# A change to a kernel

A Trainium2 kernel in Tile. Each change is traced through the code before it is run; then its result is given, and at the end why.

## The inputs

From the reference program:

~~~python
D_MODEL = 1024
BATCH = 1
SEQ = 512
DEPTH = 2
N_EVEN = (DEPTH + 1) // 2
N_ODD = DEPTH // 2
NORM_EPS = 1e-6
SSD_HEAD_DIM = 64
SSD_HEADS = 16
SSD_GROUPS = 2
SSD_HEADS_PER_GROUP = SSD_HEADS // SSD_GROUPS
SSD_STATE = 128
SSD_CHUNK = 128
CONV_WIDTH = 4
D_SSM = SSD_HEADS * SSD_HEAD_DIM
CONV_DIM = D_SSM + 2 * SSD_GROUPS * SSD_STATE
GLA_HEADS = 4
GLA_KEY_DIM = D_MODEL // 2
GLA_VAL_DIM = D_MODEL
GLA_HEAD_K = GLA_KEY_DIM // GLA_HEADS
GLA_HEAD_V = GLA_VAL_DIM // GLA_HEADS
GLA_GATE_RANK = 16
GLA_GATE_NORM = 16.0
GLA_CHUNK = 64
IN_SIZES = (D_SSM, CONV_DIM, SSD_HEADS, GLA_KEY_DIM, GLA_KEY_DIM, GLA_VAL_DIM, GLA_VAL_DIM, GLA_GATE_RANK)
IN_COLS = sum(IN_SIZES)
MIX_WIDTH = D_SSM + GLA_VAL_DIM
MLA_HEADS = 16
MLA_NOPE = 64
MLA_ROPE = 32
MLA_V = 64
MLA_Q_RANK = 384
MLA_KV_RANK = 256
ROPE_THETA = 10000.0
ATTN_BLOCK = 128
FFN_HIDDEN = -(-(8 * D_MODEL) // (3 * 256)) * 256
kernel_name = 'hybrid_ssd_gla_mla_trunk'
~~~

The reference program's inputs, by name, type and shape:

~~~text
x: float32 [1, 512, 1024]
mix_norm_even: float32 [1, 1024]
w_in_even: float32 [1, 1024, 5664]
conv_w: float32 [1, 4, 1536]
conv_b: float32 [1, 1536]
dt_bias: float32 [1, 16]
a_log: float32 [1, 16]
d_skip: float32 [1, 16]
ssd_norm: float32 [1, 1024]
gla_gk_w2: float32 [1, 16, 512]
gla_gk_b: float32 [1, 512]
gla_norm: float32 [1, 256]
w_out_even: float32 [1, 2048, 1024]
mix_norm_odd: float32 [1, 1024]
w_dqkv: float32 [1, 1024, 672]
q_lora_norm: float32 [1, 384]
w_uq: float32 [1, 384, 1536]
kv_lora_norm: float32 [1, 256]
w_ukv: float32 [1, 256, 2048]
q_nope_norm: float32 [1, 64]
q_rope_norm: float32 [1, 32]
k_nope_norm: float32 [1, 64]
k_rope_norm: float32 [1, 32]
w_o_mla: float32 [1, 1024, 1024]
ffn_norm: float32 [2, 1024]
w_gate: float32 [2, 1024, 2816]
w_up: float32 [2, 1024, 2816]
w_down: float32 [2, 2816, 1024]
~~~

## The kernel

This version passes the check below. Parts that the changes do not touch are left out, as marked.

~~~python
from contextlib import ExitStack
import concourse.bass as bass
import concourse.tile as tile
from concourse import mybir
from concourse.masks import make_identity
from concourse._compat import with_exitstack
F32 = mybir.dt.float32
F32R = mybir.dt.float32r
I32 = mybir.dt.int32
AF = mybir.ActivationFunctionType
ALU = mybir.AluOpType
AX = mybir.AxisListType
PSUM = bass.MemoryType.PSUM
DRAM = bass.MemoryType.DRAM
P = 128
T = 512
D = 1024
KD = 8
HID = 2816
KH = HID // P
EPS = 1e-6
AHEAD = 200
PV = {}
_n = 0
for _name, _cols in (
    ("n_even", 8), ("n_odd", 8), ("n_ffn", 16), ("ssd_norm", 8), ("gla_norm", 2),
    ("conv_w", 48), ("conv_b", 12), ("d_skip", 8), ("gk_b", 4), ("q_lora", 3),
    ("kv_lora", 2), ("q_gain", 1), ("k_gain", 1),
):
    PV[_name] = _n
    _n += _cols
NPV = _n
@with_exitstack
def kernel_body(ctx: ExitStack, tc: tile.TileContext, A, yT, stop=99):
    nc = tc.nc
    V, S, G, E = nc.vector, nc.scalar, nc.gpsimd, nc.tensor
    const = ctx.enter_context(tc.tile_pool(name="const", bufs=1))
    res = ctx.enter_context(tc.tile_pool(name="res", bufs=1))
    wp = ctx.enter_context(tc.tile_pool(name="wp", bufs=3))
    pacc = ctx.enter_context(tc.tile_pool(name="pacc", bufs=5, space=PSUM))
    paux = ctx.enter_context(tc.tile_pool(name="paux", bufs=3, space=PSUM))
    dpool = ctx.enter_context(tc.tile_pool(name="dpool", bufs=1, space=DRAM))
    cnt = [0]
    def nm(s):
        cnt[0] += 1
        return f"{s}_{cnt[0]}"
    def acc():
        return pacc.tile([P, T], F32, tag="acc", name=nm("acc"))
    def aux():
        return paux.tile([P, T], F32, tag="aux", name=nm("aux"))
    X = []
    for c in range(KD):
        t = res.tile([P, T], F32, tag=f"x{c}", name=f"x{c}")
        nc.sync.dma_start(t, A["xT"][c * P:(c + 1) * P, :])
        X.append(t)
    pv = const.tile([P, NPV], F32, name="pv")
    nc.scalar.dma_start(pv, A["pv"])
    def col(name, i=0, lo=0, hi=P):
        j = PV[name] + i
        return pv[lo:hi, j:j + 1]
    ident = const.tile([P, P], F32, name="ident")
    make_identity(nc, ident)
    ones = const.tile([P, 32], F32, name="ones")
    G.memset(ones, 1.0)
    sel = const.tile([P, 4, P], F32, name="sel")
# ... lines 66 to 68 left out
    tri = const.tile([P, P], F32, name="tri")
# ... lines 70 to 72 left out
    tri_i = const.tile([P, P], I32, name="tri_i")
# ... lines 74 to 76 left out
    def split(raw_ap, th, tl, bufs, pool):
        hi = pool.tile([P, T], F32R, tag=th, name=nm(th), bufs=bufs)
        lo = pool.tile([P, T], F32R, tag=tl, name=nm(tl), bufs=bufs)
        S.copy(hi, raw_ap)
        V.tensor_tensor(lo, raw_ap, hi.bitcast(F32), ALU.subtract)
        return hi, lo
    def weight(src, kc, m):
        with tc.high_priority(offset=AHEAD):
            return weight_now(src, kc, m)
    def weight_now(src, kc, m):
        raw = wp.tile([P, KD * P], F32, tag="wraw", name=nm("wraw"), bufs=2)
        r = raw[:, :kc * m]
        nc.sync.dma_start(r.rearrange("p (k m) -> p k m", k=kc), src)
        hi = wp.tile([P, KD * P], F32R, tag="whi", name=nm("whi"))
        lo = wp.tile([P, KD * P], F32R, tag="wlo", name=nm("wlo"))
        S.copy(hi[:, :kc * m], r)
        V.tensor_tensor(lo[:, :kc * m], r, hi.bitcast(F32)[:, :kc * m], ALU.subtract)
        return (hi[:, :kc * m].rearrange("p (k m) -> p k m", k=kc),
                lo[:, :kc * m].rearrange("p (k m) -> p k m", k=kc))
    def mm3(out, ah, al, bh, bl, first, last):
        E.matmul(out, ah, bh, start=first, stop=False)
        E.matmul(out, ah, bl, start=False, stop=False)
        E.matmul(out, al, bh, start=False, stop=last)
    def dense(ps, w, xs):
        n = len(xs)
        for k, (xh, xl) in enumerate(xs):
            mm3(ps, w[0][:, k, :], w[1][:, k, :], xh, xl, k == 0, k == n - 1)
    def rsqrt(pool, m, shape, tag):
        h = pool.tile(shape, I32, tag=tag + "i", name=nm(tag + "i"), bufs=1)
        y = pool.tile(shape, F32, tag=tag + "y", name=nm(tag + "y"), bufs=1)
        t = pool.tile(shape, F32, tag=tag + "t", name=nm(tag + "t"), bufs=1)
        V.tensor_scalar(h, m.bitcast(I32), 1, None, ALU.logical_shift_right)
        V.tensor_scalar(y.bitcast(I32), h, -1.0, float(0x5F3759DF), ALU.mult, ALU.add)
        for _ in range(3):
            V.tensor_tensor(t, y, y, ALU.mult)
            V.scalar_tensor_tensor(t, m, -0.5, t, ALU.mult, ALU.mult)
            V.scalar_tensor_tensor(y, t, 1.5, y, ALU.add, ALU.mult)
        return y
    def rstd(ssq, n, pool, tag):
        ps = aux()
        for c in range(4):
            E.matmul(ps[32 * c:32 * c + 32, :P], ones, ssq[:, c * P:(c + 1) * P],
                     start=True, stop=True)
        m = const.tile([P, P], F32, tag="rs_m", name=nm("rs_m"))
        V.tensor_scalar(m, ps[:, :P], 1.0 / n, EPS, ALU.mult, ALU.add)
        y = rsqrt(const, m, [P, P], "rs")
        pb = aux()
        for c in range(4):
            E.matmul(pb[:, c * P:(c + 1) * P], sel[:, c, :], y, start=True, stop=True)
        R = pool.tile([P, T], F32, tag=tag, name=nm(tag), bufs=1)
        S.copy(R, pb)
        return R
    class Norm:
        def __init__(self, gain, off, pool=res):
            self.gain, self.off, self.pool = gain, off, pool
            self.parts = []
            self.ssq = None
        def add(self, c):
            x = X[c]
            hi = self.pool.tile([P, T], F32R, tag=f"xh{c}", name=nm("xh"))
            lo = self.pool.tile([P, T], F32R, tag=f"xl{c}", name=nm("xl"))
            g = col(self.gain, self.off + c)
            S.activation(hi, x, AF.Copy, scale=g)
            V.scalar_tensor_tensor(lo, x, g, hi.bitcast(F32), ALU.mult, ALU.subtract)
            self.parts.append((hi, lo))
            sq = res.tile([P, T], F32, tag="sq", name=nm("sq"), bufs=2)
            S.activation(sq, x, AF.Square)
            if self.ssq is None:
                self.ssq = sq
            else:
                s2 = res.tile([P, T], F32, tag="ssq", name=nm("ssq"), bufs=2)
                V.tensor_tensor(s2, self.ssq, sq, ALU.add)
                self.ssq = s2
        def done(self):
            self.R = rstd(self.ssq, D, res, "R")
            return self.R
    def tok_scalar(R):
        ps = aux()
        for c in range(4):
            E.transpose(ps[:, c * P:(c + 1) * P], R[:, c * P:(c + 1) * P], ident)
        r = const.tile([P, 4], F32, tag="rtok", name=nm("rtok"))
        V.tensor_copy(r, ps.rearrange("p (c x) -> p c x", c=4)[:, :, 0])
        return r
    def gate(pool, tag, ps, R, bufs):
        h = pool.tile([P, T], F32, tag="cva", name=nm(tag + "h"), bufs=2)
        V.scalar_tensor_tensor(h, ps, 0.5, R, ALU.mult, ALU.mult)
        t = pool.tile([P, T], F32, tag="cvt", name=nm(tag + "t"), bufs=2)
        S.activation(t, h, AF.Tanh)
        g = pool.tile([P, T], F32, tag=tag, name=nm(tag), bufs=bufs)
        V.scalar_tensor_tensor(g, t, 1.0, h, ALU.add, ALU.mult)
        return g
# ... lines 168 to 170 left out
    R = nrm.done()
    xp = nrm.parts
    def out_round(r, parts, nxt=None):
        for m2 in range(4):
            w = weight(A["w_out"][r, m2], 4, 256)
            for j in range(2):
                m = 2 * m2 + j
                ps = acc()
                dense(ps, (w[0][:, :, j * P:(j + 1) * P], w[1][:, :, j * P:(j + 1) * P]), parts)
                V.tensor_tensor(X[m], X[m], ps, ALU.add)
                if nxt is not None:
                    nxt.add(m)
    ffn_norm = Norm("n_ffn", 0)
    mixp = tc.tile_pool(name="mixp", bufs=8)
    mix = mixp.__enter__()
    def to_parts(src):
        return split(src, "mxh", "mxl", 5, mix)
    with tc.tile_pool(name="gkp", bufs=1) as gkp:
        rtok = tok_scalar(R)
        w = weight(A["w_dtgk"], KD, 48)
        ps = acc()
        dense(ps[:48], w, xp)
        dg = gkp.tile([48, T], F32, name="dg")
        V.tensor_tensor(dg, ps[:48], R[:48], ALU.mult)
        w2 = gkp.tile([48, T], F32, name="w2")
        nc.scalar.dma_start(w2[32:48, :], A["gk_w2"])
        dtb = gkp.tile([P, 16], F32, name="dtb")
        nc.scalar.dma_start(dtb, A["dt_bias"].partition_broadcast(P))
        alog = gkp.tile([P, 16], F32, name="alog")
        nc.scalar.dma_start(alog, A["a_log"].partition_broadcast(P))
        rmask = gkp.tile([P, T], F32, name="rmask")
        G.memset(rmask, 1.0)
        G.memset(rmask.rearrange("p (c j) -> p c j", c=8)[:, :, 0:1], 0.0)
        gcum = gkp.tile([P, 4, T], F32, name="gcum")
        with tc.tile_pool(name="gkt", bufs=1) as gkt:
            ga = gkt.tile([P, 4, T], F32, name="ga")
            gm = gkt.tile([P, 4, T], F32, name="gm")
            for h in range(4):
                ps = aux()
                E.matmul(ps, w2[32:48, h * P:(h + 1) * P], dg[32:48, :], start=True, stop=True)
                S.activation(ga[:, h, :], ps, AF.Abs, bias=col("gk_b", h))
                V.tensor_scalar(gm[:, h, :], ps, col("gk_b", h), 0.0, ALU.add, ALU.min)
            ge = gkt.tile([P, 4, T], F32, name="ge")
            S.activation(ge, ga, AF.Exp, scale=-1.0)
            S.activation(ga, ge, AF.Ln, bias=1.0)
            V.tensor_tensor(gm, gm, ga, ALU.subtract)
            for h in range(4):
                V.tensor_tensor_scan(gcum[:, h, :], rmask, gm[:, h, :], 0.0, ALU.mult, ALU.add)
        ps = aux()
        for c in range(4):
            E.transpose(ps[:, 16 * c:16 * c + 16], dg[0:16, c * P:(c + 1) * P], ident[0:16, 0:16])
        dr = gkp.tile([P, 4, 16], F32, name="dr")
        V.tensor_tensor(dr, ps[:, :64].rearrange("p (c h) -> p c h", c=4),
                        dtb.unsqueeze(1).to_broadcast([P, 4, 16]), ALU.add)
        da = gkp.tile([P, 4, 16], F32, name="da")
        S.activation(da, dr, AF.Abs)
        S.activation(da, da, AF.Exp, scale=-1.0)
        db = gkp.tile([P, 4, 16], F32, name="db")
        V.tensor_scalar(db, da, 2.0, None, ALU.add)
        V.reciprocal(db, db)
        V.tensor_tensor(da, da, db, ALU.mult)
        V.tensor_tensor(db, da, da, ALU.mult)
        dp = gkp.tile([P, 4, 16], F32, name="dp")
        V.tensor_scalar(dp, db, 1.0 / 15, None, ALU.mult)
        for n in (13, 11, 9, 7, 5, 3):
            V.scalar_tensor_tensor(dp, dp, 1.0 / n, db, ALU.add, ALU.mult)
        V.scalar_tensor_tensor(dp, dp, 1.0, da, ALU.add, ALU.mult)
        V.tensor_scalar(dr, dr, 0.0, None, ALU.max)
        dt = gkp.tile([P, 4, 16], F32, name="dt")
        V.scalar_tensor_tensor(dt, dp, 2.0, dr, ALU.mult, ALU.add)
        av = gkp.tile([P, 16], F32, name="av")
        S.activation(av, alog, AF.Exp)
        at = gkp.tile([P, 4, 16], F32, name="at")
        V.scalar_tensor_tensor(at, dt, -1.0, av.unsqueeze(1).to_broadcast([P, 4, 16]),
                               ALU.mult, ALU.mult)
        ps = aux()
        for c in range(4):
            E.matmul(ps[:16, c * P:(c + 1) * P], at[:, c, :], tri, start=True, stop=True)
        acf = gkp.tile([16, T], F32, name="acf")
        V.tensor_copy(acf, ps[:16])
        acd = dpool.tile([16, T], F32, name="acd")
        nc.sync.dma_start(acd, acf)
        ps = aux()
        for c in range(4):
            E.transpose(ps[:, 16 * c:16 * c + 16], acf[:, c * P:(c + 1) * P], ident[0:16, 0:16])
        act = gkp.tile([P, 4, 16], F32, name="act")
        V.tensor_copy(act, ps[:, :64].rearrange("p (c h) -> p c h", c=4))
        with tc.tile_pool(name="ssd", bufs=2) as sp:
            cw = sp.tile([P, 60], F32, name="cw", bufs=1)
            j = PV["conv_w"]
            V.tensor_scalar(cw, pv[:, j:j + 60], 0.5, None, ALU.mult)
            def conv(i, tag, bufs):
                w = weight(A["w_xbc"][i], KD, P)
                ps = acc()
                dense(ps, w, xp)
                xpad = sp.tile([P, T + 3], F32, tag="xpad", name=nm("xpad"))
                G.memset(xpad[:, 0:3], 0.0)
                V.tensor_tensor(xpad[:, 3:], ps, R, ALU.mult)
                a = sp.tile([P, T], F32, tag="cva", name=nm("cva"))
                S.activation(a, xpad[:, 3:], AF.Identity, bias=cw[:, 48 + i:49 + i],
                             scale=cw[:, 36 + i:37 + i])
                for k in range(3):
                    V.scalar_tensor_tensor(a, xpad[:, k:k + T], cw[:, 12 * k + i:12 * k + i + 1], a,
                                           ALU.mult, ALU.add)
                t = sp.tile([P, T], F32, tag="cvt", name=nm("cvt"))
                S.activation(t, a, AF.Tanh)
                o = sp.tile([P, T], F32, tag=tag, name=nm(tag), bufs=bufs)
                V.scalar_tensor_tensor(o, t, 1.0, a, ALU.add, ALU.mult)
                return o
            def group(g):
                bT = conv(8 + g, "bT", 1)
                cT = conv(10 + g, "cT", 2)
                ps = aux()
                for c in range(4):
                    E.matmul(ps[:, c * P:(c + 1) * P], bT[:, c * P:(c + 1) * P],
                             cT[:, c * P:(c + 1) * P], start=True, stop=True)
                cb = sp.tile([P, 4, P], F32, tag="cb", name=nm("cb"))
                V.tensor_tensor(cb, ps.rearrange("p (c l) -> p c l", c=4),
                                tri.unsqueeze(1).to_broadcast([P, 4, P]), ALU.mult)
                ps = aux()
                for c in range(3):
                    E.transpose(ps[:, c * P:(c + 1) * P], bT[:, c * P:(c + 1) * P], ident)
                btok = sp.tile([P, 3, P], F32, tag="btok", name=nm("btok"))
                S.copy(btok, ps[:, :3 * P].rearrange("p (c l) -> p c l", c=3))
                return cb, cT, btok
            def z_gate(f):
                w = weight(A["w_z"][f], KD, P)
                ps = acc()
                dense(ps, w, xp)
                return gate(sp, "z", ps, R, 2)
            def core(f, xs, zg, cb, cT, btok):
                acb = sp.tile([P, 2, T], F32, tag="acb", name=nm("acb"))
                nc.sync.dma_start(acb, acd[2 * f:2 * f + 2, :].partition_broadcast(P))
                last = acb.rearrange("p h (c l) -> p c h l", c=4)[:, :, :, P - 1]
                te = sp.tile([P, 3, 2], F32, tag="te", name=nm("te"))
                V.tensor_tensor(te, last[:, 0:3, :], act[:, 0:3, 2 * f:2 * f + 2], ALU.subtract)
                S.activation(te, te, AF.Exp)
                cd = sp.tile([P, 2, 2], F32, tag="cd", name=nm("cd"))
                S.activation(cd, last[:, 1:3, :], AF.Exp)
                mt = sp.tile([P, 2, 4, P], F32, tag="mt", name=nm("mt"))
                for h in range(2):
                    for c in range(4):
                        V.tensor_scalar(mt[:, h, c, :], acb[:, h, c * P:(c + 1) * P],
                                        act[:, c, 2 * f + h:2 * f + h + 1], 0.0,
                                        ALU.subtract, ALU.min)
                S.activation(mt, mt, AF.Exp)
                for h in range(2):
                    V.tensor_tensor(mt[:, h], mt[:, h], cb, ALU.mult)
                ea = sp.tile([P, 3 * P], F32, tag="ea", name=nm("ea"))
                for h in range(2):
                    S.activation(ea[64 * h:64 * h + 64, :], acb[64 * h:64 * h + 64, h, P:], AF.Exp)
                ps = aux()
                for c in range(4):
                    E.transpose(ps[:, c * P:(c + 1) * P], xs[:, c * P:(c + 1) * P], ident)
                xdt = sp.tile([P, 4, 2, 64], F32, tag="xdt", name=nm("xdt"))
                V.tensor_tensor(xdt, ps.rearrange("p (c h e) -> p c h e", c=4, h=2),
                                dt[:, :, 2 * f:2 * f + 2].unsqueeze(3).to_broadcast([P, 4, 2, 64]),
                                ALU.mult)
                xde = sp.tile([P, 3, 2, 64], F32, tag="xde", name=nm("xde"), bufs=1)
                V.tensor_tensor(xde, xdt[:, 0:3], te.unsqueeze(3).to_broadcast([P, 3, 2, 64]),
                                ALU.mult)
                pst = aux()
                for c in range(3):
                    E.matmul(pst[:, c * P:(c + 1) * P], btok[:, c, :],
                             xde[:, c].rearrange("p h e -> p (h e)"), start=True, stop=True)
                hs = sp.tile([P, 3, P], F32, tag="hs", name=nm("hs"), bufs=1)
                S.copy(hs[:, 0, :], pst[:, 0:P])
                for c in (1, 2):
                    for h in range(2):
                        V.scalar_tensor_tensor(hs[:, c, 64 * h:64 * h + 64],
                                               hs[:, c - 1, 64 * h:64 * h + 64],
                                               cd[:, c - 1, h:h + 1],
                                               pst[:, c * P + 64 * h:c * P + 64 * h + 64],
                                               ALU.mult, ALU.add)
                pd = aux()
                for c in range(4):
                    for h in range(2):
                        E.matmul(pd[64 * h:64 * h + 64, c * P:(c + 1) * P], xdt[:, c, h, :],
                                 mt[:, h, c, :], start=True, stop=True)
                po = aux()
                for c in range(3):
                    E.matmul(po[:, c * P:(c + 1) * P], hs[:, c, :], cT[:, (c + 1) * P:(c + 2) * P],
                             start=True, stop=True)
                y = sp.tile([P, T], F32, tag="y", name=nm("y"), bufs=5)
                V.scalar_tensor_tensor(y, xs, col("d_skip", f), pd, ALU.mult, ALU.add)
                V.tensor_tensor(ea, po[:, :3 * P], ea, ALU.mult)
                V.tensor_tensor(y[:, P:], y[:, P:], ea, ALU.add)
                V.tensor_tensor(y, y, zg, ALU.mult)
                return y
            def group_norm(g, ys, ssq):
                Rg = rstd(ssq, 512, sp, "Rg")
                parts = []
                for j, y in enumerate(ys):
                    V.scalar_tensor_tensor(y, y, col("ssd_norm", 4 * g + j), Rg, ALU.mult, ALU.mult)
                    parts.append(to_parts(y))
                return parts
            rounds = []
            for f in range(8):
                g = f // 4
                if f % 4 == 0:
                    bc = group(g)
                    ys, ssq = [], None
                xs = conv(f, "xs", 3)
                zg = z_gate(f)
                if f == 4:
                    out_round(0, rounds[0])
                y = core(f, xs, zg, *bc)
                ys.append(y)
                sq = res.tile([P, T], F32, tag="sq", name=nm("ysq"), bufs=2)
                S.activation(sq, y, AF.Square)
                if ssq is not None:
                    V.tensor_tensor(sq, ssq, sq, ALU.add)
                ssq = sq
                if f % 4 == 3:
                    rounds.append(group_norm(g, ys, ssq))
        with tc.tile_pool(name="gla", bufs=2) as gp:
            scb = []
            for j in range(2):
                t = gp.tile([P, 4, P], F32, name=f"sc{j}", bufs=1)
                G.memset(t, 0.0)
                scb.append(t)
            def inner(h, after_dense=None):
                gc = gcum[:, h, :]
                gc8 = gc.rearrange("p (c j) -> p c j", c=8)
                el = gp.tile([P, 8], F32, tag="el", name=nm("el"))
                S.activation(el, gc8[:, :, 63], AF.Exp, scale=1.0 / 16)
                el2 = el.rearrange("p (r two) -> p r two", two=2)
                w = weight(A["w_q"][h], KD, P)
                ps = acc()
                dense(ps, w, xp)
                e1 = gp.tile([P, T], F32, tag="e1", name=nm("e1"))
                S.activation(e1, gc, AF.Exp, scale=1.0 / 16)
                qd = gp.tile([P, T], F32, tag="qd", name=nm("qd"))
                V.scalar_tensor_tensor(qd, ps, P ** -0.5, R, ALU.mult, ALU.mult)
                V.tensor_tensor(qd, qd, e1, ALU.mult)
                qp = gp.tile([P, 4, 2, 64], F32, tag="qp", name=nm("qp"))
                qd4 = qd.rearrange("p (r two j) -> p r two j", r=4, two=2)
                S.copy(qp[:, :, 0, :], qd4[:, :, 0, :])
                V.tensor_tensor(qp[:, :, 1, :], qd4[:, :, 1, :],
                                el2[:, :, 0:1].to_broadcast([P, 4, 64]), ALU.mult)
                w = weight(A["w_k"][h], KD, P)
                ps = acc()
                dense(ps, w, xp)
                kr = gp.tile([P, T], F32, tag="kr", name=nm("kr"))
                V.tensor_tensor(kr, ps, R, ALU.mult)
                e2 = gp.tile([P, T], F32, tag="e1", name=nm("e1"))
                S.activation(e2, gc, AF.Exp, scale=-1.0 / 16)
                ki = gp.tile([P, T], F32, tag="ki", name=nm("ki"))
                V.tensor_tensor(ki, kr, e2, ALU.mult)
                e3 = gp.tile([P, T], F32, tag="e1", name=nm("e3"))
                V.tensor_tensor(e3.rearrange("p (c j) -> p c j", c=8),
                                gc8[:, :, 63:64].to_broadcast([P, 8, 64]), gc8, ALU.subtract)
                S.activation(e3, e3, AF.Exp, scale=1.0 / 16)
                ke = kr
                V.tensor_tensor(ke, kr, e3, ALU.mult)
                kp = gp.tile([P, 4, 2, 64], F32, tag="kp", name=nm("kp"))
                ke4 = ke.rearrange("p (r two j) -> p r two j", r=4, two=2)
                V.tensor_tensor(kp[:, :, 0, :], ke4[:, :, 0, :],
                                el2[:, :, 1:2].to_broadcast([P, 4, 64]), ALU.mult)
                S.copy(kp[:, :, 1, :], ke4[:, :, 1, :])
                wv = [weight(A["w_v"][h, j], 4, 256) for j in range(2)]
                v = gp.tile([P, 4, 256], F32, tag="v", name=nm("v"))
                for i in range(4):
                    ps = acc()
                    for k in range(KD):
                        wh, wl = wv[k // 4]
                        xh, xl = xp[k]
                        mm3(ps[:, :256], xh[:, i * P:(i + 1) * P], xl[:, i * P:(i + 1) * P],
                            wh[:, k % 4, :], wl[:, k % 4, :], k == 0, k == KD - 1)
                    S.activation(v[:, i, :], ps[:, :256], AF.Copy, scale=rtok[:, i:i + 1])
                if after_dense is not None:
                    after_dense()
                ps = aux()
                for r in range(4):
                    a, b, d = r * P, r * P + 64, r * P + P
                    E.matmul(ps[0:64, a:b], ki[:, a:b], qd[:, a:b], start=True, stop=True)
                    E.matmul(ps[64:P, b:d], ki[:, b:d], qd[:, b:d], start=True, stop=True)
                    E.matmul(ps[0:64, b:d], ke[:, a:b], qd[:, b:d], start=True, stop=True)
                sc = scb[h % 2]
                ps4 = ps.rearrange("p (r q) -> p r q", r=4)
                V.copy_predicated(sc[0:64], tri_i[0:64].unsqueeze(1).to_broadcast([64, 4, P]), ps4[0:64])
                V.copy_predicated(sc[64:P, :, 64:P],
                                  tri_i[64:P, 64:P].unsqueeze(1).to_broadcast([64, 4, 64]),
                                  ps4[64:P, :, 64:P])
                ps = aux()
                for r in range(3):
                    E.transpose(ps[:, r * P:(r + 1) * P], kp[:, r].rearrange("p two j -> p (two j)"), ident)
                kt = gp.tile([P, 3, P], F32, tag="kt", name=nm("kt"))
                S.copy(kt, ps[:, :3 * P].rearrange("p (r d) -> p r d", r=3))
                ed = gp.tile([P, 4], F32, tag="ed", name=nm("ed"))
                V.tensor_tensor(ed, el2[:, :, 0], el2[:, :, 1], ALU.mult)
                st = gp.tile([P, 3, 256], F32, tag="st", name=nm("st"), bufs=1)
                for r in range(3):
                    ps = aux()
                    E.matmul(ps[:, :256], kt[:, r, :], v[:, r, :], start=True, stop=True)
                    if r == 0:
                        S.copy(st[:, 0, :], ps[:, :256])
                    else:
                        V.scalar_tensor_tensor(st[:, r, :], st[:, r - 1, :], ed[:, r:r + 1], ps[:, :256],
                                               ALU.mult, ALU.add)
                os, ssq = [], None
                for e in range(2):
                    ps = aux()
                    for r in range(4):
                        o = ps[:, r * P:(r + 1) * P]
                        E.matmul(o, v[:, r, e * P:(e + 1) * P], sc[:, r, :], start=True, stop=(r == 0))
                        if r:
                            E.matmul(o, st[:, r - 1, e * P:(e + 1) * P],
                                     qp[:, r].rearrange("p two j -> p (two j)"), start=False, stop=True)
                    o = gp.tile([P, T], F32, tag="o", name=nm("o"), bufs=5)
                    S.copy(o, ps)
                    os.append(o)
                    sq = res.tile([P, T], F32, tag="sq", name=nm("osq"), bufs=2)
                    S.activation(sq, o, AF.Square)
                    if e:
                        V.tensor_tensor(sq, sq, ssq, ALU.add)
                    ssq = sq
                Ro = rstd(ssq, 256, gp, "Ro")
                for e in range(2):
                    V.scalar_tensor_tensor(os[e], os[e], col("gla_norm", e), Ro, ALU.mult, ALU.mult)
                return os
            def outer(h, os):
                parts = []
                for e in range(2):
                    w = weight(A["w_g"][2 * h + e], KD, P)
                    ps = acc()
                    dense(ps, w, xp)
                    gg = gate(gp, "g", ps, R, 1)
                    V.tensor_tensor(os[e], os[e], gg, ALU.mult)
                    parts.append(to_parts(os[e]))
                return parts
# ... lines 502 to 510 left out
            out_round(3, p23, ffn_norm)
    mixp.__exit__(None, None, None)
    def ffn(layer, norm, nxt, held):
        R = norm.done()
        xp = norm.parts
        with tc.tile_pool(name="ffn", bufs=2) as fp:
            hid = []
            for c in range(KH):
                w = weight(A["w_gate"][layer, c], KD, P)
                pg = acc()
                dense(pg, w, xp)
                w = weight(A["w_up"][layer, c], KD, P)
                pu = acc()
                dense(pu, w, xp)
                g = fp.tile([P, T], F32, tag="fg", name=nm("fg"))
                V.tensor_tensor(g, pg, R, ALU.mult)
                S.activation(g, g, AF.Silu)
                u = fp.tile([P, T], F32, tag="fu", name=nm("fu"))
                V.tensor_tensor(u, pu, R, ALU.mult)
                V.tensor_tensor(u, u, g, ALU.mult)
                if c < held:
                    hid.append(split(u, f"xh{c}", f"xl{c}", 1, res))
                else:
                    hid.append(split(u, "fhh", "fhl", KH - held, fp))
            for m in range(KD):
                ps = acc()
                k0 = 0
                for j, n in enumerate((8, 8, 6)):
                    w = weight(A["w_down"][layer, m][:, k0:k0 + n, :], n, P)
                    for k in range(n):
                        mm3(ps, w[0][:, k, :], w[1][:, k, :], *hid[k0 + k], k0 + k == 0, k0 + k == KH - 1)
                    k0 += n
                V.tensor_tensor(X[m], X[m], ps, ALU.add)
                if nxt is not None:
                    nxt.add(m)
                else:
                    nc.sync.dma_start(yT[m * P:(m + 1) * P, :], X[m])
    mla_norm = Norm("n_odd", 0)
    ffn(0, ffn_norm, mla_norm if stop > 1 else None, 0)
    if stop <= 1:
        return
    R = mla_norm.done()
    xp = mla_norm.parts
    with tc.tile_pool(name="mla", bufs=2) as mp, tc.tile_pool(name="mla1", bufs=1) as m1:
        r1 = tok_scalar(R)
        tabs = []
        for who in ("q", "k"):
            gr = m1.tile([P, 32], F32, name="gr" + who)
            nc.scalar.dma_start(gr, A[who + "_rope_norm"].partition_broadcast(P))
            cs = m1.tile([P, 2, 4, 32], F32, name="cs" + who)
# ... lines 561 to 567 left out
        am = m1.tile([P, T], F32, name="am")
        G.memset(am, 0.0)
        G.affine_select(out=am[:, 3 * P:], in_=am[:, 3 * P:], compare_op=ALU.is_ge, fill=-1e30, base=0,
                        pattern=[[-1, P]], channel_multiplier=1)
        w = weight(A["w_kr"], KD, 32)
        ps = acc()
        dense(ps[:32], w, xp)
        krr = m1.tile([32, T], F32, name="krr")
        V.tensor_copy(krr, ps[:32])
        lora, lsq = {}, {}
        for who, n0, n in (("q", 0, 3), ("kv", 3, 2)):
            lora[who], ssq = [], None
            for c in range(n):
                w = weight(A["w_dqkv"][n0 + c], KD, P)
                ps = acc()
                dense(ps, w, xp)
                hi = m1.tile([P, T], F32R, name=nm("lh"))
                lo = m1.tile([P, T], F32R, name=nm("ll"))
                g = col(who + "_lora", c)
                S.activation(hi, ps, AF.Copy, scale=g)
                V.scalar_tensor_tensor(lo, ps, g, hi.bitcast(F32), ALU.mult, ALU.subtract)
                lora[who].append((hi, lo))
                sq = mp.tile([P, T], F32, tag="lsq", name=nm("lsq"))
                S.activation(sq, ps, AF.Square)
                if ssq is not None:
                    V.tensor_tensor(sq, sq, ssq, ALU.add)
                ssq = sq
            lsq[who] = ssq
        ps = aux()
        for j, who in enumerate(("q", "kv")):
            for i in range(4):
                E.matmul(ps[:, 4 * j + i:4 * j + i + 1], lsq[who][:, i * P:(i + 1) * P], ones[:, 0:1],
                         start=True, stop=True)
        lm = m1.tile([P, 2, 4], F32, name="lm")
        V.tensor_scalar(lm[:, 0], ps[:, 0:4], 1.0 / 384, None, ALU.mult)
        V.tensor_scalar(lm[:, 1], ps[:, 4:8], 1.0 / 256, None, ALU.mult)
        r1b = r1.unsqueeze(1).to_broadcast([P, 2, 4])
        V.tensor_tensor(lm, lm, r1b, ALU.mult)
        V.tensor_tensor(lm, lm, r1b, ALU.mult)
        V.tensor_scalar(lm, lm, EPS, None, ALU.add)
        cf = rsqrt(m1, lm, [P, 2, 4], "lr")
        V.tensor_tensor(cf, cf, r1b, ALU.mult)
        def rope(dst, src, tab, shape):
            h = shape[2]
            ra = tab[:, 0].unsqueeze(2).to_broadcast(shape)
            rb = tab[:, 1].unsqueeze(2).to_broadcast(shape)
            t = mp.tile(shape, F32, tag=f"rt{h}", name=nm("rt"), bufs=1)
            V.tensor_tensor(t[:, :, :, 0:16], src[:, :, :, 16:32], rb[:, :, :, 0:16], ALU.mult)
            V.tensor_tensor(t[:, :, :, 16:32], src[:, :, :, 0:16], rb[:, :, :, 16:32], ALU.mult)
            V.tensor_tensor(dst, src, ra, ALU.mult)
            V.tensor_tensor(dst, dst, t, ALU.add)
        ps = aux()
        for i in range(4):
            E.transpose(ps[:, 32 * i:32 * i + 32], krr[:, i * P:(i + 1) * P], ident[0:32, 0:32])
        kt = m1.tile([P, 4, 1, 32], F32, name="krtok")
        V.tensor_tensor(kt[:, :, 0, :], ps[:, :P].rearrange("p (i r) -> p i r", i=4),
                        r1.unsqueeze(2).to_broadcast([P, 4, 32]), ALU.mult)
        ksq = m1.tile([P, 4, 32], F32, name="krsq")
        V.tensor_tensor(ksq, kt[:, :, 0, :], kt[:, :, 0, :], ALU.mult)
        km = m1.tile([P, 4], F32, name="krm")
# ... lines 628 to 631 left out
        kro = m1.tile([P, 4, 1, 32], F32, name="kro")
        rope(kro, kt, tabs[1], [P, 4, 1, 32])
        ps = aux()
        for i in range(4):
            E.transpose(ps[0:32, i * P:(i + 1) * P], kro[:, i, 0, :], ident)
        NK = 6
        kT = []
        for j in range(NK):
            t = m1.tile([96, T], F32, name=f"kT{j}")
# ... lines 641 to 644 left out
            kT.append(t)
        scale = 96 ** -0.5
        oparts = []
        def project(g):
            qs = mp.tile([P, 4, 4, 96], F32, tag="qs", name=nm("qs"))
            wqs = [weight(A["w_uq"][g, j], 3, 192) for j in range(2)]
            for i in range(4):
                ps = acc()
                for j in range(2):
                    for k in range(3):
# ... lines 655 to 660 left out
            ks = mp.tile([P, 4, 4, 64], F32, tag="ks", name=nm("ks"))
            v = mp.tile([P, 4, 4, 64], F32, tag="v", name=nm("v"))
# ... lines 663 to 671 left out
            sq = mp.tile([P, 16, 96], F32, tag="sq", name=nm("sq"), bufs=1)
            st = mp.tile([P, 3, 16], F32, tag="st", name=nm("st"))
# ... lines 674 to 684 left out
            rr = mp.tile([P, 16, 32], F32, tag="rr", name=nm("rr"), bufs=1)
# ... lines 686 to 691 left out
        def attend(g, qs, ks, v):
            for hp in range(2):
# ... lines 694 to 706 left out
                for j in range(2):
# ... lines 708 to 711 left out
                    qT = mp.tile([96, T], F32, tag="qT", name=nm("qT"), bufs=4)
                    S.activation(qT, ps[0:96, :], AF.Copy, scale=col("q_gain", 0, 0, 96))
                    sc = mp.tile([P, 10 * P], F32, tag="sc", name=nm("sc"))
                    mx = mp.tile([P, 4], F32, tag="mx", name=nm("mx"))
                    rs = mp.tile([P, 4], F32, tag="rs", name=nm("rs"))
# ... lines 717 to 735 left out
                    pt = mp.tile([P, 10 * P], F32, tag="pt", name=nm("pt"))
# ... lines 737 to 767 left out
    with tc.tile_pool(name="xw2", bufs=1) as xw2:
# ... lines 769 to 780 left out
    def pieces(w, kc, m):
        return np.ascontiguousarray(w.reshape(kc, P, -1, m).transpose(2, 1, 0, 3))
# ... lines 783 to 803 left out
    def cols(vec):
        return vec.reshape(-1, P).T
# ... lines 806 to 826 left out
def kernel(**inputs):
# ... lines 828 to 834 left out
    for name, a in laid.items():
        arrays[f"in_{name}_dram"] = a
        args[name] = nc.dram_tensor(f"in_{name}_dram", a.shape, mybir.dt.from_np(a.dtype), kind="ExternalInput").ap()
    out = nc.dram_tensor("out_0_dram", (D, T), F32, kind="ExternalOutput").ap()
# ... lines 839 to 844 left out
~~~

## The check

Each version is built for the chip and then run in the instruction-level simulator with its race detector on. The run must end, and the outputs must be finite and agree with the reference within bounds. A version can fail by a data race, a semaphore race, a deadlock, NaN or inf, wrong values, a read of memory that it has not written, or a refusal by the build. The simulator fills memory that was never written with NaN and refuses most reads of bytes that still belong to an earlier tile. Tile gives a tile its slot at its first write; tiles of one tag take their slots in the order in which the code first writes them, while other ready work may be reordered; a deadlock over slots is found when the kernel is built.

## Change 1, to the kernel above

~~~diff
--- before.py
+++ after.py
@@ -20,6 +20,7 @@
 KH = HID // P
 EPS = 1e-6
 AHEAD = 200
+VALUES = (1, 2, 3, 4)
 PV = {}
 _n = 0
 for _name, _cols in (
@@ -144,9 +145,8 @@
             if self.ssq is None:
                 self.ssq = sq
             else:
-                s2 = res.tile([P, T], F32, tag="ssq", name=nm("ssq"), bufs=2)
-                V.tensor_tensor(s2, self.ssq, sq, ALU.add)
-                self.ssq = s2
+                V.tensor_tensor(sq, self.ssq, sq, ALU.add)
+                self.ssq = sq
         def done(self):
             self.R = rstd(self.ssq, D, res, "R")
             return self.R
@@ -186,51 +186,51 @@
     def to_parts(src):
         return split(src, "mxh", "mxl", 5, mix)
     with tc.tile_pool(name="gkp", bufs=1) as gkp:
+        gkt_pool = tc.tile_pool(name="gkt", bufs=1)
+        gkt = gkt_pool.__enter__()
         rtok = tok_scalar(R)
         w = weight(A["w_dtgk"], KD, 48)
         ps = acc()
         dense(ps[:48], w, xp)
-        dg = gkp.tile([48, T], F32, name="dg")
+        dg = gkt.tile([48, T], F32, name="dg")
         V.tensor_tensor(dg, ps[:48], R[:48], ALU.mult)
-        w2 = gkp.tile([48, T], F32, name="w2")
+        w2 = gkt.tile([48, T], F32, name="w2")
         nc.scalar.dma_start(w2[32:48, :], A["gk_w2"])
-        dtb = gkp.tile([P, 16], F32, name="dtb")
+        dtb = gkt.tile([P, 16], F32, name="dtb")
         nc.scalar.dma_start(dtb, A["dt_bias"].partition_broadcast(P))
-        alog = gkp.tile([P, 16], F32, name="alog")
+        alog = gkt.tile([P, 16], F32, name="alog")
         nc.scalar.dma_start(alog, A["a_log"].partition_broadcast(P))
-        rmask = gkp.tile([P, T], F32, name="rmask")
+        rmask = gkt.tile([P, T], F32, name="rmask")
         G.memset(rmask, 1.0)
         G.memset(rmask.rearrange("p (c j) -> p c j", c=8)[:, :, 0:1], 0.0)
         gcum = gkp.tile([P, 4, T], F32, name="gcum")
-        with tc.tile_pool(name="gkt", bufs=1) as gkt:
-            ga = gkt.tile([P, 4, T], F32, name="ga")
-            gm = gkt.tile([P, 4, T], F32, name="gm")
-            for h in range(4):
-                ps = aux()
-                E.matmul(ps, w2[32:48, h * P:(h + 1) * P], dg[32:48, :], start=True, stop=True)
-                S.activation(ga[:, h, :], ps, AF.Abs, bias=col("gk_b", h))
-                V.tensor_scalar(gm[:, h, :], ps, col("gk_b", h), 0.0, ALU.add, ALU.min)
-            ge = gkt.tile([P, 4, T], F32, name="ge")
-            S.activation(ge, ga, AF.Exp, scale=-1.0)
-            S.activation(ga, ge, AF.Ln, bias=1.0)
-            V.tensor_tensor(gm, gm, ga, ALU.subtract)
-            for h in range(4):
-                V.tensor_tensor_scan(gcum[:, h, :], rmask, gm[:, h, :], 0.0, ALU.mult, ALU.add)
+        ga = gkt.tile([P, 4, T], F32, name="ga")
+        gm = gkt.tile([P, 4, T], F32, name="gm")
+        for h in range(4):
+            ps = aux()
+            E.matmul(ps, w2[32:48, h * P:(h + 1) * P], dg[32:48, :], start=True, stop=True)
+            S.activation(ga[:, h, :], ps, AF.Abs, bias=col("gk_b", h))
+            V.tensor_scalar(gm[:, h, :], ps, col("gk_b", h), 0.0, ALU.add, ALU.min)
+        S.activation(ga, ga, AF.Exp, scale=-1.0)
+        S.activation(ga, ga, AF.Ln, bias=1.0)
+        V.tensor_tensor(gm, gm, ga, ALU.subtract)
+        for h in range(4):
+            V.tensor_tensor_scan(gcum[:, h, :], rmask, gm[:, h, :], 0.0, ALU.mult, ALU.add)
         ps = aux()
         for c in range(4):
             E.transpose(ps[:, 16 * c:16 * c + 16], dg[0:16, c * P:(c + 1) * P], ident[0:16, 0:16])
-        dr = gkp.tile([P, 4, 16], F32, name="dr")
+        dr = gkt.tile([P, 4, 16], F32, name="dr")
         V.tensor_tensor(dr, ps[:, :64].rearrange("p (c h) -> p c h", c=4),
                         dtb.unsqueeze(1).to_broadcast([P, 4, 16]), ALU.add)
-        da = gkp.tile([P, 4, 16], F32, name="da")
+        da = gkt.tile([P, 4, 16], F32, name="da")
         S.activation(da, dr, AF.Abs)
         S.activation(da, da, AF.Exp, scale=-1.0)
-        db = gkp.tile([P, 4, 16], F32, name="db")
+        db = gkt.tile([P, 4, 16], F32, name="db")
         V.tensor_scalar(db, da, 2.0, None, ALU.add)
         V.reciprocal(db, db)
         V.tensor_tensor(da, da, db, ALU.mult)
         V.tensor_tensor(db, da, da, ALU.mult)
-        dp = gkp.tile([P, 4, 16], F32, name="dp")
+        dp = gkt.tile([P, 4, 16], F32, name="dp")
         V.tensor_scalar(dp, db, 1.0 / 15, None, ALU.mult)
         for n in (13, 11, 9, 7, 5, 3):
             V.scalar_tensor_tensor(dp, dp, 1.0 / n, db, ALU.add, ALU.mult)
@@ -238,15 +238,15 @@
         V.tensor_scalar(dr, dr, 0.0, None, ALU.max)
         dt = gkp.tile([P, 4, 16], F32, name="dt")
         V.scalar_tensor_tensor(dt, dp, 2.0, dr, ALU.mult, ALU.add)
-        av = gkp.tile([P, 16], F32, name="av")
+        av = gkt.tile([P, 16], F32, name="av")
         S.activation(av, alog, AF.Exp)
-        at = gkp.tile([P, 4, 16], F32, name="at")
+        at = gkt.tile([P, 4, 16], F32, name="at")
         V.scalar_tensor_tensor(at, dt, -1.0, av.unsqueeze(1).to_broadcast([P, 4, 16]),
                                ALU.mult, ALU.mult)
         ps = aux()
         for c in range(4):
             E.matmul(ps[:16, c * P:(c + 1) * P], at[:, c, :], tri, start=True, stop=True)
-        acf = gkp.tile([16, T], F32, name="acf")
+        acf = gkt.tile([16, T], F32, name="acf")
         V.tensor_copy(acf, ps[:16])
         acd = dpool.tile([16, T], F32, name="acd")
         nc.sync.dma_start(acd, acf)
@@ -254,7 +254,8 @@
         for c in range(4):
             E.transpose(ps[:, 16 * c:16 * c + 16], acf[:, c * P:(c + 1) * P], ident[0:16, 0:16])
         act = gkp.tile([P, 4, 16], F32, name="act")
-        V.tensor_copy(act, ps[:, :64].rearrange("p (c h) -> p c h", c=4))
+        V.tensor_scalar(act, ps[:, :64].rearrange("p (c h) -> p c h", c=4), -1.0, None, ALU.mult)
+        gkt_pool.__exit__(None, None, None)
         with tc.tile_pool(name="ssd", bufs=2) as sp:
             cw = sp.tile([P, 60], F32, name="cw", bufs=1)
             j = PV["conv_w"]
@@ -284,13 +285,13 @@
                 for c in range(4):
                     E.matmul(ps[:, c * P:(c + 1) * P], bT[:, c * P:(c + 1) * P],
                              cT[:, c * P:(c + 1) * P], start=True, stop=True)
-                cb = sp.tile([P, 4, P], F32, tag="cb", name=nm("cb"))
+                cb = sp.tile([P, 4, P], F32, tag="cb", name=nm("cb"), bufs=1)
                 V.tensor_tensor(cb, ps.rearrange("p (c l) -> p c l", c=4),
                                 tri.unsqueeze(1).to_broadcast([P, 4, P]), ALU.mult)
                 ps = aux()
                 for c in range(3):
                     E.transpose(ps[:, c * P:(c + 1) * P], bT[:, c * P:(c + 1) * P], ident)
-                btok = sp.tile([P, 3, P], F32, tag="btok", name=nm("btok"))
+                btok = sp.tile([P, 3, P], F32, tag="btok", name=nm("btok"), bufs=1)
                 S.copy(btok, ps[:, :3 * P].rearrange("p (c l) -> p c l", c=3))
                 return cb, cT, btok
             def z_gate(f):
@@ -303,19 +304,17 @@
                 nc.sync.dma_start(acb, acd[2 * f:2 * f + 2, :].partition_broadcast(P))
                 last = acb.rearrange("p h (c l) -> p c h l", c=4)[:, :, :, P - 1]
                 te = sp.tile([P, 3, 2], F32, tag="te", name=nm("te"))
-                V.tensor_tensor(te, last[:, 0:3, :], act[:, 0:3, 2 * f:2 * f + 2], ALU.subtract)
+                V.tensor_tensor(te, last[:, 0:3, :], act[:, 0:3, 2 * f:2 * f + 2], ALU.add)
                 S.activation(te, te, AF.Exp)
                 cd = sp.tile([P, 2, 2], F32, tag="cd", name=nm("cd"))
                 S.activation(cd, last[:, 1:3, :], AF.Exp)
                 mt = sp.tile([P, 2, 4, P], F32, tag="mt", name=nm("mt"))
                 for h in range(2):
                     for c in range(4):
-                        V.tensor_scalar(mt[:, h, c, :], acb[:, h, c * P:(c + 1) * P],
-                                        act[:, c, 2 * f + h:2 * f + h + 1], 0.0,
-                                        ALU.subtract, ALU.min)
-                S.activation(mt, mt, AF.Exp)
+                        S.activation(mt[:, h, c, :], acb[:, h, c * P:(c + 1) * P], AF.Exp,
+                                     bias=act[:, c, 2 * f + h:2 * f + h + 1])
                 for h in range(2):
-                    V.tensor_tensor(mt[:, h], mt[:, h], cb, ALU.mult)
+                    V.scalar_tensor_tensor(mt[:, h], mt[:, h], 1.0, cb, ALU.min, ALU.mult)
                 ea = sp.tile([P, 3 * P], F32, tag="ea", name=nm("ea"))
                 for h in range(2):
                     S.activation(ea[64 * h:64 * h + 64, :], acb[64 * h:64 * h + 64, h, P:], AF.Exp)
@@ -364,6 +363,19 @@
                     V.scalar_tensor_tensor(y, y, col("ssd_norm", 4 * g + j), Rg, ALU.mult, ALU.mult)
                     parts.append(to_parts(y))
                 return parts
+            vt = {}
+            def values(h):
+                wv = [weight(A["w_v"][h, j], 4, 256) for j in range(2)]
+                v = gkp.tile([P, 4, 256], F32, name=f"v{h}")
+                for i in range(4):
+                    ps = acc()
+                    for k in range(KD):
+                        wh, wl = wv[k // 4]
+                        xh, xl = xp[k]
+                        mm3(ps[:, :256], xh[:, i * P:(i + 1) * P], xl[:, i * P:(i + 1) * P],
+                            wh[:, k % 4, :], wl[:, k % 4, :], k == 0, k == KD - 1)
+                    S.activation(v[:, i, :], ps[:, :256], AF.Copy, scale=rtok[:, i:i + 1])
+                vt[h] = v
             rounds = []
             for f in range(8):
                 g = f // 4
@@ -372,8 +384,10 @@
                     ys, ssq = [], None
                 xs = conv(f, "xs", 3)
                 zg = z_gate(f)
-                if f == 4:
+                if f == 5:
                     out_round(0, rounds[0])
+                if f in VALUES:
+                    values(VALUES.index(f))
                 y = core(f, xs, zg, *bc)
                 ys.append(y)
                 sq = res.tile([P, T], F32, tag="sq", name=nm("ysq"), bufs=2)
@@ -390,6 +404,7 @@
                 G.memset(t, 0.0)
                 scb.append(t)
             def inner(h, after_dense=None):
+                v = vt[h]
                 gc = gcum[:, h, :]
                 gc8 = gc.rearrange("p (c j) -> p c j", c=8)
                 el = gp.tile([P, 8], F32, tag="el", name=nm("el"))
@@ -428,16 +443,6 @@
                 V.tensor_tensor(kp[:, :, 0, :], ke4[:, :, 0, :],
                                 el2[:, :, 1:2].to_broadcast([P, 4, 64]), ALU.mult)
                 S.copy(kp[:, :, 1, :], ke4[:, :, 1, :])
-                wv = [weight(A["w_v"][h, j], 4, 256) for j in range(2)]
-                v = gp.tile([P, 4, 256], F32, tag="v", name=nm("v"))
-                for i in range(4):
-                    ps = acc()
-                    for k in range(KD):
-                        wh, wl = wv[k // 4]
-                        xh, xl = xp[k]
-                        mm3(ps[:, :256], xh[:, i * P:(i + 1) * P], xl[:, i * P:(i + 1) * P],
-                            wh[:, k % 4, :], wl[:, k % 4, :], k == 0, k == KD - 1)
-                    S.activation(v[:, i, :], ps[:, :256], AF.Copy, scale=rtok[:, i:i + 1])
                 if after_dense is not None:
                     after_dense()
                 ps = aux()
~~~

### Trace

1. The diff, hunk by hunk.
- a. `VALUES = (1, 2, 3, 4)`: new constant.
- b. `Norm.add`: tag "ssq" dropped; the running sum goes into the new "sq" tile (bufs=2).
- c. Pool `gkt` opens at the top of `gkp`; `dg, w2, dtb, alog, rmask, dr, da, db, dp, av, at, acf` move into it; `ge` dropped, Exp in place on `ga`.
- d. `act` is stored negated; `gkt` exits after it.
- e. `cb`, `btok`: bufs 2 to 1.
- f. `te` uses add; `mt` becomes eight ScalarE `Exp` with `bias=act[...]`, then `min 1.0`, times `cb`.
- g. `values(h)`: tiles `v0..v3` in `gkp`, pacc, weight tags; called at f = 1..4.
- h. `out_round(0, ...)` moves from f == 4 to f == 5.
- i. `inner` takes `vt[h]`; its own projection is removed.

2. Hunk b. Can two "sq" slots carry the sum? c=0: sq0 in slot A, `self.ssq = sq0`. c=1: Square into slot B, then `tensor_tensor(sq, self.ssq, sq)` reads A and B, writes B; sq0 is then free. c=2: sq2 takes A, reads B. c=7: slot B, reads A; `rstd` reads it. Does another "sq" user fall inside a chain? `ffn_norm.add` is called in `out_round(3, p23, ffn_norm)`, after the `inner` calls whose "osq" ends in its own `rstd`; `mla_norm.add` runs in the down loop of `ffn`, which allocates no "sq". Lines 168 to 170 and 502 to 510 are left out; in the printed lines at most two tiles are live.

3. Hunks c, d. Is any `gkt` tile read after `gkt_pool.__exit__`? `core` reads `acd` (dpool), `act`, `dt` (gkp); `inner` reads `gcum` (gkp), `values` reads `rtok` (const). `acf` is last read by `dma_start(acd, acf)` and the transposes, both before the exit. Each tile has its own name, hence its own tag. `gkt` opens after `gkp` and closes before `ssd` opens, so nesting is kept. `ga`: Abs, Exp in place, Ln in place is elementwise over an identical range, value ln(1+exp(-|x|)) as before. `tensor_scalar(act, ps...)` has one PSUM input on VectorE, which is legal.

4. Hunk e. `group(1)` is called at f=4 before `conv(4)`; the last readers of group 0's `cb` and `btok` are in `core(3)`, earlier in the code and dependent on nothing from group 1. One slot only delays the write.

5. Hunk g. `values(0..3)` run at f=1,2,3,4, so `vt[0..3]` exist before the gla pool opens. Each call holds two "whi" and two "wlo" tiles of three slots, 4×256 = 1024 columns = `KD*P`. `v[:, i, :]` is written for i=0..3, the whole tile, before `inner`. `rtok` has tag "rtok", one slot, retaken only by `tok_scalar` in the MLA part, after all four reads. pacc: each `ps` is drained by its `activation` straight away.

6. Hunk h. Does delaying `out_round(0)` close a slot cycle? "mxh"/"mxl" have 5 slots. `group_norm(0)` at f=3 takes 4; `out_round(0)` at f=5 reads and frees them; `group_norm(1)` comes at f=7. Tag "y", 5 slots: y0..y3 are freed by `to_parts` at f=3. `X[m]` is updated by `out_round`, while `values` and `conv` read `xp`, which are separate tiles. No cycle forms.

7. Space. `gkp` gains 4 × 4 KiB = 16 KiB. It loses `dg, w2, rmask, acf` (2 KiB each, 8 KiB) and the small tiles. "ssq" frees 4 KiB, `cb` 2 KiB, `btok` 1.5 KiB: the ssd phase changes by about +0.5 KiB less the small tiles. The gla phase also drops tag "v", 8 KiB. The `gkt` phase holds `ga`, `gm` (16 KiB) plus about 10 KiB, without the ssd pool. The full total needs left-out lines and cannot be formed; growth is near zero.

8. Hunk f, signs. `act` is now −cum. `te = last + act` equals the old `last − cum`, at most 0. The only readers of `act` are `te` and `mt`, both changed. The bias is a `[P,1]` fp32 SBUF pointer, legal for ScalarE. `acb` is written by the DMA at the top of `core`.

9. Hunk f, values. Old: `min(acb − act, 0)` came before `Exp`, so the argument never exceeded 0. New: the `Exp` argument is `acb[s, h, l] + act[s]` = cum[l] − cum[s] for partition s, column l, with no clamp. `at = −dt·exp(a_log)` is negative, and the matmul with `tri` forms its running sum inside each 128-token chunk, so cum falls with the token index. For l ≥ s the argument is ≤ 0. For l < s it is positive: the sum of dt·A over tokens l+1..s. At s=127, l=0 that is 127 terms. fp32 ends near e^88.7, so the true value leaves fp32 once dt·A averages above 88.7/127 ≈ 0.70 for any of 16 heads in any of 4 chunks.

10. Is that size reached? `dt` is softplus of the normalised projection plus `dt_bias`; A is `exp(a_log)`. `setup_inputs` is not printed, so the numbers are not fixed by the lines. Worked cases: dt ≈ 0.7 (bias near 0) with A = 1 already gives 0.70; dt ≈ 0.05 with A = 16 gives 0.8; dt ≈ 0.01 with A = 8 gives 0.08, sum 10, finite. With a projection term of unit spread added to the bias, the mean of softplus rises further. Overflow in at least one of the 64 (head, chunk) pairs is likely, not certain. The first case is met at some f in `core`, in the lower-left corner of `mt[:, h, c, :]`.

11. Does the overflow reach the output? The next instruction on those bytes is `scalar_tensor_tensor(mt, mt, 1.0, cb, ALU.min, ALU.mult)`: min(+inf, 1.0) = 1.0, and `cb` is zero there through `tri`, so 1.0 × 0 = 0. For l ≥ s, min(exp(x), 1) equals exp(min(x, 0)). The final values therefore match the old ones provided the activation returns +inf or a large finite number rather than NaN. The Trainium skill, "ScalarE: Activation LUTs", states that out-of-range inputs are clamped in the profile stage and that +Inf maps to +Inf for exp; what a large finite argument gives exactly, the Trainium skill does not say. What the lines do show: `mt` holds the unclamped exponential as the output of one instruction and as the input of the next, and where step 9's sum passes 88.7 that value has no finite fp32 form. That is an inf on the way, before `min` removes it.

12. Neighbours and removed waits. The eight new activations sit between `activation(cd, ...)` and `activation(ea...)` on ScalarE, all `Exp`, writing disjoint slices of `mt`; Tile orders the VectorE read after them. The block removed from `inner` carried waits on its own weights and pacc tiles; the `v` reads now wait on writes in `values`.

13. Weighing. Slots, pool lifetimes, signs and space close in steps 2 to 8. The one open fault is the clamp moved behind the exponential: `S.activation(mt[:, h, c, :], acb..., AF.Exp, bias=act...)` likely yields inf in `mt` for l < s, on every schedule, if the drawn `a_log` and `dt_bias` are large enough. A pass remains possible, since `ALU.min` with 1.0 restores finite values before any matmul and the inputs are not printed. A refusal for space ranks third. The forecast is an inf in `mt` during `core`.

Verdict before the run: it produces NaN or inf (chance of passing: 42 in 100).

### Result

The version produced NaN or inf.

~~~text
NonfiniteError: dt.float32@acb_320_1962_set+512:[[1024, 128], [1, 128]]_acted has 735 nonfinite elements, 4.486083984375%
~~~

## Trying a fix

Steps 9 and 13 name this fault. The message's `acb` at +512, with row step 1024 = 2 × 512 and 128 columns, is h = 1, c = 0: one biased `AF.Exp`, 735 of 16384 results nonfinite. The repair must clamp before `Exp`; negated `act` can stay.

~~~diff
--- before.py
+++ after.py
@@ -312,6 +312,8 @@
                 for h in range(2):
                     for c in range(4):
-                        S.activation(mt[:, h, c, :], acb[:, h, c * P:(c + 1) * P], AF.Exp,
-                                     bias=act[:, c, 2 * f + h:2 * f + h + 1])
+                        V.tensor_scalar(mt[:, h, c, :], acb[:, h, c * P:(c + 1) * P],
+                                        act[:, c, 2 * f + h:2 * f + h + 1], 0.0,
+                                        ALU.add, ALU.min)
+                S.activation(mt, mt, AF.Exp)
                 for h in range(2):
                     V.scalar_tensor_tensor(mt[:, h], mt[:, h], 1.0, cb, ALU.min, ALU.mult)
~~~

The add uses the negated `act`, so `Exp` gets min(cum[l] − cum[s], 0), never above 0, for all 16 heads and 4 chunks. The later `ALU.min` with 1.0 is then harmless. No tile or slot changes, and the build already accepted the space. The `te` and `ea` arguments are at most 0. The remaining risk is a fault later in the run, in `values`, the delayed `out_round` or `inner`; the trace found none there. Chance of passing: 90 in 100.

The patched version passed the check.

The run confirms that the clamp before `Exp` removes the nonfinite values, and that the negated `act` with `ALU.add` agrees with the reference. It was not run on a chip. The patch cures the fault and gives up part of hunk f: the eight `V.tensor_scalar` instructions of each `core` call return, now with `ALU.add`, and `Exp` is one activation again. The `ALU.min` with 1.0 stays, now redundant. No other printed line needs the same mend.

## Why change 1 failed

The rule that decides the case comes from the message: a nonfinite activation result stops the run, before `ALU.min` with `1.0` executes. Before the change, `ALU.subtract, ALU.min` with `0.0` protected these lines by bounding the argument ahead of `Exp`.

Likely only the checker objects, since min(+inf, 1.0) is 1.0 and `cb` is masked by `tri`. The Trainium skill, "ScalarE: Activation LUTs", states that out-of-range inputs are clamped; a chip was not run.

The trace in hindsight. Step 9 decided it: the unclamped argument is positive for l < s, and 88.7/127 ≈ 0.70 holds on recount. Step 11 placed the inf before `min`.

The result settles step 10's doubt: the drawn inputs overflow. Step 10's worked cases were guesses, since `setup_inputs` is not printed; step 9 took the direction of `tri` from its use, its fill being left out; steps 2 and 7 rested partly on left-out lines. The build accepted the space, closing step 13's refusal. The patched version keeps the pool, slot and `values` edits and the negated `act`, and passes, which is in line with steps 2 to 8.

To carry over. When a change moves a clamp or mask from before an `Exp` to after it, work out the largest argument over the masked elements too; beyond about 88.7 the exponential has no finite fp32 value, and the simulator stops at that activation even though a later `min` would remove the inf.
